# A change to a kernel

A Trainium2 kernel in raw Bass. Each change is traced through the code before it is run; then its result is given, and at the end why.

## The inputs

From the reference program:

~~~python
D_MODEL = 2048
BATCH = 1
SEQ = 256
DEPTH = 2
S5_WIDTH = D_MODEL // 2
S5_GROUP = 16
S5_GROUPS = S5_WIDTH // S5_GROUP
S5_STATE = 64
DA_HEADS = 8
DA_HEAD_DIM = 64
DA_V_DIM = 2 * DA_HEAD_DIM
DA_WIDTH = DA_HEADS * DA_V_DIM
E_IN = 2 * S5_WIDTH + 4 * DA_WIDTH
E_OUT = S5_WIDTH + DA_WIDTH
FOX_HEADS = 16
FOX_HEAD_DIM = D_MODEL // FOX_HEADS
FOX_WIDTH = FOX_HEADS * FOX_HEAD_DIM
O_IN = 4 * FOX_WIDTH + FOX_HEADS
Q_BLOCK = 128
N_EVEN = (DEPTH + 1) // 2
N_ODD = DEPTH // 2
EPS = 1e-6
kernel_name = "hybrid_s5_diffattn_fox_block"
~~~

The reference program's inputs, by name, type and shape:

~~~text
x: float32 [1, 256, 2048]
e_norm: float32 [1, 2048]
e_w_in: float32 [1, 2048, 6144]
e_w_out: float32 [1, 2048, 2048]
s5_lambda_re: float32 [1, 64, 64]
s5_lambda_im: float32 [1, 64, 64]
s5_log_dt: float32 [1, 64]
s5_b_re: float32 [1, 64, 64, 16]
s5_b_im: float32 [1, 64, 64, 16]
s5_c_re: float32 [1, 64, 16, 64]
s5_c_im: float32 [1, 64, 16, 64]
s5_d: float32 [1, 1024]
s5_w_glu: float32 [1, 1024, 1024]
s5_b_glu: float32 [1, 1024]
da_q_norm: float32 [1, 128]
da_k_norm: float32 [1, 128]
da_lambda_q1: float32 [1, 64]
da_lambda_k1: float32 [1, 64]
da_lambda_q2: float32 [1, 64]
da_lambda_k2: float32 [1, 64]
da_out_norm: float32 [1, 128]
o_norm: float32 [1, 2048]
o_w_in: float32 [1, 2048, 8208]
o_b_f: float32 [1, 16]
o_w_out: float32 [1, 2048, 2048]
fox_q_norm: float32 [1, 128]
fox_k_norm: float32 [1, 128]
~~~

## The kernel

This version passes the check below. Parts that the changes do not touch are left out, as marked.

~~~python
from contextlib import ExitStack
import math
import numpy as np
import concourse.bass as bass
from concourse import mybir
F32 = mybir.dt.float32
F32R = mybir.dt.float32r
I32 = mybir.dt.int32
ALU = mybir.AluOpType
ACT = mybir.ActivationFunctionType
AX = mybir.AxisListType
P = 128
# ... lines 13 to 16 left out
CW = 512
UK = 2
UNITS = KT // UK
RING = 4
LEAD, TLEAD = 3, 2
S5W = 1024
CT = S5W // P
GP = 32
HOP = 4
NCH = T // HOP
TB = 8
TH = TB // 2
DA_PAIRS = 4
# ... lines 30 to 43 left out
CH_Z = CH_DA + 2 * DA_PAIRS
# ... lines 45 to 50 left out
FREE_Z = FREE_DA + DA_PAIRS
# ... lines 52 to 100 left out
def build(nc, d, out_dram):
    ctx = ExitStack()
    with ctx:
        def sb(name, shape, dt=F32):
            return ctx.enter_context(nc.sbuf_tensor(name, shape, dt))
        def sem(name):
            return ctx.enter_context(nc.semaphore(name))
# ... lines 108 to 112 left out
        with nc.sbuf_tensor("early", [P, 4, CT * T], F32) as early:
# ... lines 114 to 118 left out
        scr = sb("scr", [P, SCR])
        con = sb("con", [P, CON])
        used = {"scr": 0, "con": 0}
        def carve(name, *shape, parts=P):
            buf = scr if name == "scr" else con
            n = int(np.prod(shape))
            at = used[name]
            used[name] += n
            assert used[name] <= (SCR if name == "scr" else CON), (name, used[name])
            v = buf[0:parts, at:at + n]
            if len(shape) == 2:
                v = v.rearrange("p (a b) -> p a b", a=shape[0])
            if len(shape) == 3:
                v = v.rearrange("p (a b c) -> p a b c", a=shape[0], b=shape[1])
            return v
        ident = carve("con", P)
# ... lines 135 to 195 left out
        wf = lamv.rearrange("p a b -> p (a b)").rearrange("p (k n) -> p k n", k=KT)
        f_sb = carve("scr", T, parts=32)
        nct = carve("scr", T, parts=16)
        nks = carve("scr", T)
        sel = carve("scr", 16)
        c_sb = carve("scr", NT, 16)
        ls = carve("scr", NT, 16)
        lsa = carve("scr", NT, 16)
        used["scr"] = main0
        glu_s = carve("scr", CT, T)
        used["scr"] = 0
        rows_e = carve("scr", P, parts=16)
        rows = carve("scr", P, parts=37)
        lamr_r = carve("scr", P, parts=GP)
        lami_r = carve("scr", P, parts=GP)
# ... lines 211 to 217 stand in the diff
        assert used["scr"] <= main0
        used["scr"] = main0
        flat = carve("scr", main1 - main0)
        tab_t = [x.rearrange("p r n -> p (r n)").rearrange("p (i c) -> p i c", i=TB) for x in prod]
        bt = [flat[:, 4096 + 512 * k:4608 + 512 * k].rearrange("p (a h) -> p a h", a=GP) for k in range(2)]
        ca_t, *cc = [flat[:, at:at + 640].rearrange("p (i k h) -> p i k h", i=TB, k=5) for at in (3072, 3840, 4480)]
        ba_t = [x.rearrange("p r n -> p (r n)").rearrange("p (i s h) -> p i s h", i=TB, s=HOP) for x in prod]
        phc = carve("scr", 4, GP + 2)
        with nc.sbuf_tensor("mg", [P, TB, NCH], F32) as mg:
            pass
        wf2 = sb("wf2", [P, KT, 32], F32R)
        nck = wf2.rearrange("p a b -> p (a b)").rearrange("p (h t) -> p h t", h=2)
        ones_r = sb("ones_r", [P, P], F32R)
        phr = sb("phr", [P, GP], F32R)
        ph_hi, ph_lo, mag_all, ph_all = (phc[:, k, 0:GP] for k in range(4))
# ... lines 233 to 239 left out
        bc_all = early[:, 1, :].rearrange("p (b f n) -> p b f n", b=DA_PAIRS, f=4)
        bank = [ctx.enter_context(nc.psum_tensor(f"bank{i}", [P, CW], F32)) for i in range(8)]
        acc = [bank[0:2], bank[2:4]]
        trb, scb, xb, yb = bank[4], bank[5], bank[6], bank[7]
# ... lines 244 to 251 left out
        rows_in, par_in, bc_in, s5_in, wf_in, res_in = (sem(n) for n in
            ("rows_in", "par_in", "bc_in", "s5_in", "wf_in", "res_in"))
# ... lines 254 to 260 left out
        c_ps_in, bc_b, bc_c, pw_done, zeros = (sem(n) for n in
            ("c_ps_in", "bc_b", "bc_c", "pw_done", "zeros"))
# ... lines 263 to 289 left out
        def fox_no(i, h):
            return FOX_HEADS * i + (2 * DA_PAIRS + h)
        def fox_score(i, h):
            return FOX_HEADS * i + (4 * DA_PAIRS + h)
# ... lines 294 to 301 left out
        def _(sp):
            def load(c, j, src):
                dst = raw[:, j % RING, :]
                if isinstance(c, int) and (c, j) == (0, 0):
                    sp.dma_start(dst[:, 0:CW], src[:, 0, :]).then_inc(raw_half, 16)
                    sp.dma_start(dst[:, CW:2 * CW], src[:, 1, :]).then_inc(raw_in[0], 32)
                elif len(src.shape) == 3:
                    sp.dma_start(dst.rearrange("p (k n) -> p k n", k=src.shape[1]), src).then_inc(raw_in[j % RING], 32)
                else:
                    dst = dst.rearrange("p (k b n) -> p k b n", k=UK, b=2)
                    for k in range(UK):
                        sp.dma_start(dst[:, k, :, :], src[:, k, :, :]).then_inc(raw_in[j % RING], 16)
            def chunk(c, cols, rot_kt=0):
                for j in range(UNITS):
                    src = cols(j)
# ... lines 317 to 319 left out
                    load(c, j, src)
            w_e, w_eo, w_o, w_oo, w_g = d["e_w_in"][0], d["e_w_out"][0], d["o_w_in"][0], d["o_w_out"][0], d["s5_w_glu"][0]
            def s5_cols(j):
                if c == 0:
                    q = slice(j * UK * P, (j + 1) * UK * P)
# ... lines 325 to 335 left out
            steps_of(w_e, 2 * S5W, S5W, CH_DA, DA_PAIRS)
# ... lines 337 to 339 left out
            sp.wait_ge(y_ps, DA_PAIRS)
# ... lines 341 to 358 left out
        def _(pe):
            def unit_ready(c, j):
                pe.wait_ge(lo_done, (c * UNITS) + (j + 1))
            def rows_unit(c, j, left, kts, pair, out=None):
# ... lines 363 to 368 left out
                for a, t in order:
# ... lines 370 to 376 left out
                    mm = nc.tensor.matmul(o, l_lo, w_hi, start=False, stop=last)
                    if end and (a, t) == (UK - 1, 0):
                        mm.then_inc(first_half, 1)
                mm.then_inc(unit_used, 1)
            def cols_unit(c, j, right, kt_of, banks, nk, width, late=False):
# ... lines 382 to 384 left out
                for a in range(nk):
# ... lines 386 to 392 left out
                    for n in range(width // P):
# ... lines 394 to 397 left out
                        w_hi, w_lo = wh[:, j % RING, at:at + P], wl[:, j % RING, at:at + P]
                        nc.tensor.matmul(o, w_hi, rh[:, kt, :], start=first and n % 2 == 0, stop=False, skip_group_check=True)
                        nc.tensor.matmul(o, w_hi, rl[:, kt, :], start=False, stop=False, skip_group_check=True)
                        mm = nc.tensor.matmul(o, w_lo, rh[:, kt, :], start=False, stop=last, skip_group_check=True)
                        if late and last and n == 3:
                            mm.then_inc(glu_half, 1)
                mm.then_inc(unit_used, 1)
            def chunk_start(pair, free):
                pe.wait_ge(acc_free[pair], free + 1)
            def qk_turn(a, h):
                if h == 0:
                    pe.wait_ge(qk_ready, 2 * a + 2)
                n = head_no(a, h)
                if a:
                    if h:
# ... lines 413 to 418 stand in the diff
                        at = b * T + h * HD
                        mm = nc.tensor.transpose(o[:, b * T + t * P:b * T + (t + 1) * P],
                                                 qk[:, t, at:at + HD], ident)
                mm.then_inc(qkt_ps, 1)
            def scores(a, h, comp):
                k = 2 * h + comp
                n = score_no(a, k)
                if comp == 0:
                    pe.wait_ge(qkt_sb, head_no(a, h) + 1)
                if k:
                    pe.wait_ge(sc_max, n)
                else:
                    pe.wait_ge(yt_lo, head_no(a, 0) + 1)
                for o, t, w in ((0, 1, T), (T, 0, P)):
                    mm = nc.tensor.matmul(scb[:, o:o + w], s_sb[:, 2 * h + comp, t * P:(t + 1) * P],
                                          qkt[:, h, 1, 0:w], start=True, stop=True)
                mm.then_inc(sc_ps, 1)
            def p_turn(a, h):
# ... lines 437 to 442 left out
                for b in range(3):
                    mm = nc.tensor.transpose(trb[:, b * P:(b + 1) * P],
                                             s_sb[:, 2 * h, b * P:(b + 1) * P], ident)
                mm.then_inc(pt_ps, 1)
# ... lines 447 to 459 left out
            def y_turn(a, h):
# ... lines 461 to 465 left out
                for t in range(NT):
                    mm = nc.tensor.transpose(o[:, t * P:(t + 1) * P], y_o[:, h, t, :], ident)
                mm.then_inc(yt_ps, 1)
# ... lines 469 to 482 left out
            def fox_qk_turn(i, h):
                n = fox_no(i, h)
                if h == 0:
                    pe.wait_ge(qk_ready, 4 * i + (2 * DA_PAIRS + 4))
# ... lines 487 to 489 left out
                for b, x in enumerate((q_f, k_f)):
                    for t in range(NT):
                        mm = nc.tensor.transpose(trb[:, b * T + t * P:b * T + (t + 1) * P],
                                                 x[:, t, h * HD:(h + 1) * HD], ident)
                mm.then_inc(qkt_ps, 1)
            def fox_scores(i, h):
# ... lines 496 to 498 left out
                for o, t, w in ((0, 1, T), (T, 0, P)):
                    nc.tensor.matmul(scb[:, o:o + w], qkt[:, h % 2, 0, t * P:(t + 1) * P],
                                     qkt[:, h % 2, 1, 0:w], start=True, stop=False)
                    mm = nc.tensor.matmul(scb[:, o:o + w], ones_r[:, :], nck[:, h % 2, 0:w],
                                          start=False, stop=True)
                mm.then_inc(sc_ps, 1)
            def fox_p_turn(i, h):
# ... lines 506 to 510 left out
                for b in range(3):
                    mm = nc.tensor.transpose(trb[:, b * P:(b + 1) * P], s_sb[:, h, b * P:(b + 1) * P], ident)
                mm.then_inc(pt_ps, 1)
# ... lines 514 to 523 left out
            def fox_y_turn(i, h):
                pe.wait_ge(y_ready, fox_no(i, h) + 2)
                pe.wait_ge(yt_lo, fox_no(i, h) + 1)
                for t in range(NT):
                    mm = nc.tensor.transpose(xb[:, t * P:(t + 1) * P], y_o[:, h % 2, t, :], ident)
                mm.then_inc(yt_ps, 1)
            def fox_early(i, s):
                if s in FOX_QKT:
                    fox_qk_turn(i, FOX_QKT[s])
                if s in FOX_SC:
                    fox_scores(i, FOX_SC[s])
                if s in FOX_PT:
                    fox_p_turn(i, FOX_PT[s])
            def fox_late(i, s, at_pv, at_pt, at_yt):
                if s in at_yt:
                    fox_y_turn(i, at_yt[s])
                if s in at_pv:
                    fox_values(i, at_pv[s])
                if s in at_pt:
                    fox_p_turn(i, at_pt[s])
# ... lines 544 to 550 stand in the diff
                    pe.wait_ge(qkt_sb, head_no(i, 1) + 1)
                    if i:
                        pe.wait_ge(x_read, 2 * i)
                else:
                    pe.wait_ge(xin_sb, 4 * i + (k - 1))
                o = (xb, yb)[k % 2]
                for e in range(2):
                    for r in range(2):
                        at = (2 * e + r) * P
                        mm = nc.tensor.transpose(o[:, at:at + P], ba[:, r, 2 * k + e, :], ident)
                mm.then_inc(t_ps, 1)
            def s5_near(i, h):
                pe.wait_ge(xin_sb, 4 * i + (3 + h))
                if h == 0:
                    pe.wait_ge(cc_done, 2 * i + 2)
                    pe.wait_ge(dd_done, i + 1)
                o = (xb, yb)[h]
                for e in range(TH):
# ... lines 569 to 572 left out
                    mm = nc.tensor.matmul(o[0:32, at:at + 16], ident[:, 32 * e:32 * e + 32],
                                          diag_d[:, h, :], start=False, stop=True)
                mm.then_inc(near_ps, 1)
            def s5_in_x(i, h):
# ... lines 577 to 581 left out
                for e in range(TH):
                    t = TH * h + e
                    for r in range(2):
                        at = r * (TH * NCH) + e * NCH
                        mm = nc.tensor.matmul(o[:, at:at + NCH], xin[:, t, r, :], u4[:, TB * i + t, :], start=True, stop=True)
                mm.then_inc(x_ps, 1)
# ... lines 588 to 593 left out
            def s5_out_y(i, h):
# ... lines 595 to 597 left out
                for e in range(TH):
                    t = TH * h + e
                    for r in range(2):
                        mm = nc.tensor.matmul(xb[:, t * NCH + 1:(t + 1) * NCH], ca[:, r, t, 32:32 + P],
                                              hst[h][:, r, e * NCH:(e + 1) * NCH - 1], start=False, stop=r == 1,
                                              skip_group_check=True)
                if h:
                    mm.then_inc(y_ps, 1)
            def s5(n, s):
                for i in range(DA_PAIRS):
# ... lines 608 to 624 left out
            nc.tensor.transpose(xb[:, 0:16], rows_e, ident[0:16, 0:16]).then_inc(prm_ps, 1)
            def tiles(b):
                pe.wait_ge(x_in[b], 16)
                if b >= 2:
                    pe.wait_ge(tile_lo, 2 * (b - 1))
                for e in range(2):
                    for t in range(NT):
                        kt = 2 * b + e
                        mm = nc.tensor.transpose(bank[4 + b % 2][:, e * T + t * P:e * T + (t + 1) * P],
                                                 res[:, t, kt * P:(kt + 1) * P], ident)
                mm.then_inc(tile_ps, 1)
            def parameters():
                pe.wait_ge(par_in, 16 * 12)
                pe.wait_ge(prm_ld, 1)
                nc.tensor.transpose(xb[:, 64:96], lamr_r, ident[0:GP, 0:GP])
                nc.tensor.transpose(xb[:, 96:128], lami_r, ident[0:GP, 0:GP])
                nc.tensor.transpose(xb[:, 160:197], rows, ident[0:37, 0:37])
                pe.wait_ge(prm_rows, 1)
                nc.tensor.transpose(xb[:, 128:160], ldt_r.rearrange("p a b -> p (a b)"), ident[0:GP, 0:GP])\
# ... lines 644 to 657 stand in the diff
                    nc.tensor.transpose(yb[:, 0:P], ident, ident)
            for b in range(TLEAD):
                tiles(b)
                if b == 0:
                    warm(6)
            for c in range(2):
                chunk_start(c, 0)
                for j in range(UNITS):
                    if c == 0:
                        pe.wait_ge(tile_lo, UK * (j + 1))
                    cols_unit(CH_S5 + c, j, (xh, xl), lambda a: UK * j + a, acc[c], UK, CW)
                    if c == 0 and j + TLEAD < UNITS:
                        tiles(j + TLEAD)
                    if c == 1 and j == 1:
                        pe.wait_ge(diag_done, 1)
                        nc.tensor.matmul(yb[:, 0:T], ones, rbc, start=True, stop=True).then_inc(rbc_ps, 1)
# ... lines 674 to 687 left out
            for i in range(DA_PAIRS):
                step(i, i == 0)
            for c in range(2):
                chunk_start(c, FREE_Z)
                for j in range(UNITS):
                    cols_unit(CH_Z + c, j, (xh, xl), lambda a: UK * j + a, acc[c], UK, CW)
                    s5(DA_PAIRS, c * UNITS + j)
                    attention(DA_PAIRS - 1, c * UNITS + j)
            glu_banks = [acc[0][0], acc[0][1], acc[1][0], acc[1][1]]
            pe.wait_ge(s5_lo, DA_PAIRS)
# ... lines 698 to 700 left out
            def x1_turn(n):
                pe.wait_ge(x1_done, 2 * (n + 1))
                if n == 0:
                    pe.wait_ge(yt_lo, 2 * DA_PAIRS + 1)
                for b in range(2):
                    o = bank[4 + 2 * (n % 2) + b]
                    if n >= 2:
                        pe.wait_ge(x1_lo, 4 * (n - 2) + 2 * b + 2)
                    for e in range(2):
                        for t in range(NT):
                            at = (2 * b + e) * P
                            mm = nc.tensor.transpose(o[:, e * T + t * P:e * T + (t + 1) * P],
                                                     x1_st[n % 2][:, t, at:at + P], ident)
                    mm.then_inc(x1_ps, 1)
            for n in range(4):
                if n:
                    pe.wait_ge(glu_sig, CT)
                if n == 3:
                    pe.wait_ge(x1_done, 4)
                for j in range(UNITS):
                    if n == 0 and j == 0:
                        pe.wait_ge(yt_lo, 2 * DA_PAIRS + 1)
# ... lines 723 to 728 left out
            def fox_gates():
                pe.wait_ge(wf_lo, 1)
                for kt in range(KT):
                    for x, first, last in ((xh, kt == 0, False), (xl, False, kt == KT - 1)):
                        mm = nc.tensor.matmul(yb[0:32, 0:T], wf2[:, kt, :], x[:, kt, :], start=first, stop=last)
                mm.then_inc(f_ps, 1)
            def fox_turn():
                pe.wait_ge(f_sbuf, 1)
                for t in range(NT):
                    mm = nc.tensor.transpose(yb[:, 400 + 32 * t:432 + 32 * t], f_sb[:, t * P:(t + 1) * P], ident[0:32, 0:32])
                mm.then_inc(f_tps, 1)
# ... lines 740 to 793 left out
        def split_hi(act, c, j):
# ... lines 795 to 798 left out
            nc.scalar.activation(wh[:, j % RING, :], raw[:, j % RING, :], ACT.Copy).then_inc(hi_done, 1)
# ... lines 800 to 803 left out
            nc.vector.tensor_tensor(wl[:, j % RING, :], raw[:, j % RING, :],
                                    wh[:, j % RING, :].bitcast(F32), ALU.subtract).then_inc(lo_done, 1)
        @block.scalar
        def _(act):
            link = act_link.inc
            def bc(src, n):
                return src.rearrange("(a n) -> a n", a=1).to_broadcast([P, n])
            act.dma_start(rows_e, d["e_norm"][0].rearrange("(a n) -> a n", n=P)).then_inc(rows_in, 16)
            small = [(rows[at:at + n, :], d[name][0].rearrange("(a n) -> a n", n=P), par_in) for at, name, n in
                     ((0, "o_norm", 16), (16, "s5_d", 8), (24, "s5_b_glu", 8), (32, "da_q_norm", 1),
                      (33, "da_k_norm", 1), (34, "fox_q_norm", 1), (35, "fox_k_norm", 1), (36, "da_out_norm", 1))]
            small += [(lamr_r, d["s5_lambda_re"][0].rearrange("(a b) p -> a (b p)", b=2), par_in),
                      (lami_r, d["s5_lambda_im"][0].rearrange("(a b) p -> a (b p)", b=2), par_in),
                      (ldt_in, d["s5_log_dt"][0].rearrange("(a b) -> a b", b=2), par_in),
                      (bf, bc(d["o_b_f"][0], 16), par_in)]
            matrices = [(b_n[:, at, :, :], d[name][0].rearrange("(a b) p h -> (b p) a h", b=2), s5_in)
# ... lines 820 to 827 stand in the diff
                    kt = 2 * b + e
                    nc.scalar.activation(xh[:, kt, :], bank[4 + b % 2][:, e * T:(e + 1) * T],
                                         ACT.Copy, scale=e_col[:, kt:kt + 1]).then_inc(tile_hi, 1)
            def squares(t):
                nc.scalar.activation(junk, res[:, t, :], ACT.Square, accum_out=ssq[:, t:t + 1]).then_inc(ssq_done, 1)
                act.wait_ge(ssq_done, t + 1)
            act.wait_ge(prm_ps, 1)
            nc.scalar.activation(e_col, xb[:, 0:16], ACT.Copy).then_inc(prm_ld, 1)
            act.wait_ge(prm_ld, 1)
            tiles_up(0)
            act.wait_ge(raw_half, 16)
            nc.scalar.activation(wh[:, 0, 0:CW], raw[:, 0, 0:CW], ACT.Copy).then_inc(hi_half, 1)
            act.wait_ge(raw_in[0], 32)
            nc.scalar.activation(wh[:, 0, CW:2 * CW], raw[:, 0, CW:2 * CW], ACT.Copy).then_inc(hi_done, 1)
            tiles_up(1)
            for j in range(1, LEAD):
                split_hi(act, 0, j)
            def chunk_tokens(half, k):
                act.wait_ge(acc_free[half], 2)
                s, q = k // 4, k % 4
                src = uz[32 * q:32 * q + 32, 4 * half:4 * half + 4, :].rearrange("p k (c s) -> p k c s", s=HOP)
                dst = u4[32 * s:32 * s + 32, 16 * half:16 * half + 16, :].rearrange("p (k q) c -> p k q c", q=4)
# ... lines 850 to 859 stand in the diff
                nc.scalar.activation(cos_t[:, half, :], sin_t[:, half, :], ACT.Abs).then_inc(tab_abs, 1)
                nc.scalar.activation(sin_t[:, half, :], sin_t[:, half, :], ACT.Sin, scale=SIN_SCALE)
                act.wait_ge(tab_abs, k + 1)
                nc.scalar.activation(cos_t[:, half, :], cos_t[:, half, :], ACT.Sin, scale=-SIN_SCALE, bias=half_pi)\
                    .then_inc(tab_done, 1)
            def s5_turned(i, k):
                act.wait_ge(t_ps, 4 * i + (k + 1))
                if k == 0:
                    act.wait_ge(x_ps, 2 * i)
                nc.scalar.activation(xin[:, 2 * k:2 * k + 2, :, :].rearrange("p i r n -> p (i r n)"), (xb, yb)[k % 2][:, :],
                                     ACT.Copy).then_inc(xin_sb, 1)
            def s5_near(i, h):
                act.wait_ge(near_ps, 2 * i + (h + 1))
                if h == 0:
                    act.wait_ge(y_ps, i) if i else act.wait_ge(zeros, 2)
                    act.wait_ge(group_done, 1)
                src = (xb, yb)[h][0:32, 0:256].rearrange("p (i k c) -> p i k c", i=TH, k=HOP)
                for s in range(HOP):
                    dst = near[32 * s:32 * s + 32, TH * h:TH * h + TH, :].rearrange("p i (k g c) -> p i k g c", k=HOP, g=2)
                    for g in range(2):
                        ins = nc.scalar.activation(dst[:, :, HOP - 1 - s:HOP, g, :], src[:, :, 0:s + 1, :], ACT.Copy,
                                                   scale=of_group[0:32, g:g + 1])
                ins.then_inc(near_sb, 1)
            def s5_pad(i, r):
# ... lines 884 to 886 left out
                for g in range(2):
                    at = slice(64 * g, 64 * g + 64)
                    dst = ca[at, r, :, :].rearrange("p i (k h) -> p (i k) h", k=5)[:, :, 16 * g:16 * g + 16]
                    ins = nc.scalar.activation(dst, cc[r][at].rearrange("p i k h -> p (i k) h"), ACT.Copy)
                if r:
                    ins.then_inc(ca_done, 1)
            def s5_gelu(i, k):
                act.wait_ge(y_ps, i + 1)
                src = xb[32 * k:32 * k + 32, :].rearrange("p (k q c) -> p k q c", k=2, q=4)
                for q in range(4):
                    dst = uz[32 * q:32 * q + 32, 2 * i:2 * i + 2, :].rearrange("p k (c s) -> p k c s", s=HOP)
                    ins = nc.scalar.activation(dst[:, :, :, k], src[:, :, q, :], ACT.Gelu_apprx_tanh)
                ins.then_inc(gelu_done, 1)
            def s5_high(i):
                act.wait_ge(gelu_done, HOP * i + HOP)
                nc.scalar.activation(yh[:, 2 * i:2 * i + 2, :], uz[:, 2 * i:2 * i + 2, :], ACT.Copy).then_inc(s5_hi, 1)
            def s5(n, s):
                for i in range(DA_PAIRS):
# ... lines 905 to 920 left out
            def params(c, j):
                if (c, j) == (1, 3):
                    act.wait_ge(prm_ps, 2)
                    nc.scalar.activation(colp[:, 16:53], xb[:, 160:197], ACT.Copy).then_inc(prm_ld, 1)
# ... lines 925 to 927 left out
                if (c, j) == (1, 6):
                    act.wait_ge(prm_ang, 2)
                    nc.scalar.activation(mag_all, prm[4], ACT.Exp, scale=float(HOP))
                    nc.scalar.activation(prm[9], prm[4], ACT.Exp).then_inc(prm_exp, 1)
                    act.wait_ge(lambda_done, 1)
                    nc.scalar.activation(lt[:, 2:4], lt[:, 0:2], ACT.Exp).then_inc(prm_exp, 1)
                    act.wait_ge(prm_ang, 3)
                    nc.scalar.activation(prm[11], prm[10], ACT.Sin, scale=SIN_SCALE).then_inc(prm_trig, 1)
                    nc.scalar.activation(prm[13], prm[10], ACT.Abs).then_inc(prm_trig, 1)
                    act.wait_ge(prm_trig, 2)
                    nc.scalar.activation(prm[12], prm[13], ACT.Sin, scale=-SIN_SCALE, bias=half_pi).then_inc(prm_trig, 1)
            for c in range(2):
                for j in range(UNITS):
                    if c == 0 and j + TLEAD < UNITS:
                        tiles_up(j + TLEAD)
                    split_hi(act, c, j + LEAD)
                    if c == 0:
                        for dst, src, arrived in small[2 * j:2 * j + 2]:
                            act.dma_start(dst, src).then_inc(arrived, 16)
# ... lines 947 to 954 stand in the diff
                            for k in (2 * j - 6, 2 * j - 5):
                                chunk_tokens(k // 16, k % 16)
# ... lines 957 to 964 stand in the diff
            def qk_out(i):
                act.wait_ge(unit_used, i * (2 * UNITS) + (UNITS * (CH_DA + 1) + 1))
                if not (isinstance(i, int) and i == 0):
                    act.wait_ge(qkt_ps, i * 2)
                nc.scalar.activation(qk[:, 0, :], acc[0][0][:, :], ACT.Copy, scale=r_tok[:, 0:1])
                nc.scalar.activation(qk[:, 1, :], acc[0][1][:, :], ACT.Copy, scale=r_tok[:, 1:2]).then_inc(acc_free[0], 1)
            def qk_square(i, t):
                first = isinstance(i, int) and i == 0
                act.wait_ge(acc_free[0], i + (FREE_DA + 2))
                if t or not first:
                    act.wait_ge(qk_ss, i * NT + t)
                if t == 0 and not first:
                    act.wait_ge(p_ready, i * 2)
                nc.scalar.activation(s_sb[:, 1:4:2, 0:T], qk[:, t, :].rearrange("p (a b) -> p a b", a=2), ACT.Square)\
                    .then_inc(qk_sq, 1)
            def v_out_of(i):
# ... lines 981 to 983 left out
                for t in range(NT):
                    ins = nc.scalar.activation(vz[:, t, 0:T], acc[1][t][:, 0:T], ACT.Copy, scale=r_tok[:, t:t + 1])
                ins.then_inc(v_out, 1)
            def z_out(i):
                act.wait_ge(v_out, i + 1)
                for t in range(NT):
                    ins = nc.scalar.activation(vz[:, t, T:2 * T], acc[1][t][:, T:2 * T], ACT.Silu, scale=r_tok[:, t:t + 1])
                ins.then_inc(acc_free[1], 1)
            def qkt_out(a, h):
                act.wait_ge(qkt_ps, head_no(a, h) + 1)
                o = (trb, yb)[h]
                for c in range(2):
                    nc.scalar.activation(s_sb[:, 2 * h + c, 0:T], o[:, 0:T], ACT.Copy, scale=g_half[:, c:c + 1])
                nc.scalar.activation(qkt[:, h, 1, :], o[:, T:2 * T], ACT.Copy, scale=g_qk[0][:, 1:2]).then_inc(qkt_sb, 1)
# ... lines 998 to 1004 left out
            def pt_out(a, h):
                n = head_no(a, h)
                act.wait_ge(pt_ps, n + 1)
                nc.scalar.activation(p_t[:, h, :], trb[:, 0:3 * P], ACT.Copy).then_inc(pt_sb, 1)
            def out_squares(a, h):
                act.wait_ge(pv_ps, head_no(a, h) + 1)
                for t in range(NT):
                    ins = nc.scalar.activation(y_o[:, h, t, :], scb[:, t * P:(t + 1) * P], ACT.Square, scale=HD ** -0.5,
                                               accum_out=sso[:, 2 * h + t:2 * h + t + 1])
                ins.then_inc(pv_ssq, 1)
            def yt_out(a, h):
# ... lines 1016 to 1018 left out
                nc.scalar.activation(yh[:, bass.ds(kt, 1), :], (trb, scb)[h][:, 0:T].rearrange("p (a t) -> p a t", a=1), ACT.Copy,
                                     scale=g_dao).then_inc(yt_hi, 1)
# ... lines 1021 to 1054 left out
            def fox_out(i, c):
# ... lines 1056 to 1065 left out
                for t in range(NT):
                    ins = nc.scalar.activation(x[:, t, :], acc[c % 2][t][:, :], ACT.Silu if c == 3 else ACT.Copy,
                                               scale=r[:, t:t + 1])
                ins.then_inc(acc_free[c % 2], 1)
            def fox_square(i, b, t):
                if t == 0:
                    act.wait_ge(acc_free[b], 2 * i + (FREE_FOX + 2))
                act.wait_ge(qk_ss, 4 * i + (2 * DA_PAIRS + 2 * b + t - 1))
                nc.scalar.activation(sq[:, t, :], (q_f, k_f)[b][:, t, :], ACT.Square).then_inc(qk_sq, 1)
            def fox_cols(i, h):
# ... lines 1076 to 1078 left out
                nc.scalar.activation(cq[:, 2 * (h % 2):2 * (h % 2) + 2].rearrange("p (a b) -> p a b", b=1),
                                     c_sb[:, :, bass.ds(place(act, FOX_HEADS * i + h), 1)], ACT.Copy).then_inc(fox_cq, 1)
            def fox_qkt_out(i, h):
# ... lines 1082 to 1085 left out
                for b in range(2):
                    ins = nc.scalar.activation(qkt[:, h % 2, b, :], trb[:, b * T:(b + 1) * T], ACT.Copy,
                                               scale=g_qk[1][:, b:b + 1])
# ... lines 1089 to 1096 left out
            def fox_pt_out(i, h):
                act.wait_ge(pt_ps, fox_no(i, h) + 1)
                act.wait_ge(pv_ps, fox_no(i, h) - 1)
                nc.scalar.activation(p_t[:, h % 2, :], trb[:, 0:3 * P], ACT.Copy).then_inc(pt_sb, 1)
            def fox_yt_out(i, h):
                act.wait_ge(yt_ps, fox_no(i, h) + 1)
                kt = place(act, FOX_HEADS * i + h)
                nc.scalar.activation(yh[:, bass.ds(kt, 1), :], xb[:, 0:T].rearrange("p (a t) -> p a t", a=1), ACT.Copy)\
# ... lines 1105 to 1129 left out
            for i in range(DA_PAIRS):
                step(i, i == 0, setup if i == 0 else None)
            for s in range(2 * UNITS):
                s5(DA_PAIRS, s)
                attention(DA_PAIRS - 1, s)
# ... lines 1135 to 1139 left out
            def glu_up(n):
                act.wait_ge(glu_y, n + 1)
                nc.scalar.activation(yh[:, n, :], uz[:, n, :], ACT.Copy).then_inc(glu_hi, 1)
            nc.scalar.activation(junk2, half_pi, ACT.Sigmoid)
            for n in range(CT):
# ... lines 1145 to 1150 left out
            def x1_up(n):
                for e in range(4):
# ... lines 1153 to 1155 left out
                    nc.scalar.activation(xh[:, kt, :], bank[4 + 2 * (n % 2) + e // 2][:, e % 2 * T:(e % 2 + 1) * T],
                                         ACT.Copy, scale=o_col[:, kt:kt + 1]).then_inc(x1_hi, 1)
# ... lines 1158 to 1173 left out
            def side(s):
                if s == 0:
                    x1_up(3)
                if s == 2:
                    act.wait_ge(wf_in, 16)
                    nc.scalar.activation(wf2[:, :, 0:16], wf, ACT.Copy).then_inc(wf_hi, 1)
                if s == 8:
                    act.wait_ge(f_ps, 1)
                    nc.scalar.activation(f_sb, yb[0:32, 0:T], ACT.Copy).then_inc(f_sbuf, 1)
                if s == 10:
# ... lines 1184 to 1186 left out
                    nc.scalar.activation(lsa, lsa, ACT.Exp, scale=-1.0).then_inc(f_abs, 1)
# ... lines 1188 to 1190 left out
                if s == 13:
                    act.wait_ge(c_ps, 1)
                    nc.scalar.activation(c_sb, yb[:, 64:96].rearrange("p (a b) -> p a b", a=2), ACT.Copy).then_inc(c_done, 1)
# ... lines 1194 to 1216 left out
        def _(dve):
# ... lines 1218 to 1227 left out
            def tiles_low(b):
                dve.wait_ge(tile_hi, 2 * b + 2)
                for e in range(2):
                    kt = 2 * b + e
                    v.scalar_tensor_tensor(out=xl[:, kt, :], in0=bank[4 + b % 2][:, e * T:(e + 1) * T],
# ... lines 1233 to 1235 left out
            for half, done, then in ((0, hi_half, lo_half), (1, hi_done, lo_done)):
                at = slice(half * CW, (half + 1) * CW)
# ... lines 1238 to 1242 left out
            def diagonal():
                dve.wait_ge(r_done, 1)
                dve.wait_ge(pool_const, 1)
                for t in range(NT):
                    ins = v.tensor_scalar(rbc[:, t * P:(t + 1) * P], ident, r_tok[:, t:t + 1], None, ALU.mult)
# ... lines 1248 to 1296 left out
                link(v.tensor_tensor(ki, ki, den, ALU.mult))
            def powers():
                pr, pi = pw[:, 0, :, :], pw[:, 1, :, :]
                v.memset(pr[:, 0, :], 1.0)
                v.memset(pi[:, 0, :], 0.0)
                for k in (1, 2):
                    r, i = pr[:, k, :], pi[:, k, :]
                    v.tensor_tensor(t1, r, r, ALU.mult)
                    v.tensor_tensor(t2, i, i, ALU.mult)
                    link(v.scalar_tensor_tensor(out=pi[:, 2 * k, :], in0=r, scalar=2.0, in1=i, op0=ALU.mult, op1=ALU.mult))
                    link(v.tensor_tensor(pr[:, 2 * k, :], t1, t2, ALU.subtract))
                v.tensor_tensor(t1, pr[:, 1, :], pr[:, 2, :], ALU.mult)
                v.tensor_tensor(t2, pi[:, 1, :], pi[:, 2, :], ALU.mult)
                v.tensor_tensor(n, pr[:, 1, :], pi[:, 2, :], ALU.mult)
                link(v.tensor_tensor(a, pi[:, 1, :], pr[:, 2, :], ALU.mult))
# ... lines 1312 to 1318 stand in the diff
                for f, (y, z), op in ((0, (br, bi), ALU.subtract), (1, (bi, br), ALU.add)):
                    v.tensor_tensor(bt[0], y, wide(kr), ALU.mult)
                    link(v.tensor_tensor(bt[1], z, wide(ki), ALU.mult))
                    link(v.tensor_tensor(bc_all[:, :, f, :], *(x.rearrange("p (b i) h -> p b (i h)", b=DA_PAIRS) for x in bt), op))
                v.memset(junk1[:, 0:1], 0.0).then_inc(bc_b, 1)
            def gains():
                dve.wait_ge(bc_in, 16 * 4)
                dve.wait_ge(prm_ld, 2)
                v.tensor_scalar(g_qk[0][:, 0:1], g_qk[0][:, 0:1], 64 ** -0.5, None, ALU.mult)
                v.tensor_scalar(g_qk[1][:, 0:1], g_qk[1][:, 0:1], float(HD) ** -0.5, None, ALU.mult)
                v.tensor_reduce(ident16, ident.rearrange("p (a h) -> p h a", h=16), AX.X, ALU.add)
                link(v.tensor_reduce(quarter, ident.rearrange("p (a h) -> p a h", h=16), AX.X, ALU.add))
                v.tensor_reduce(of_group, quarter.rearrange("p (q g) -> p g q", g=2), AX.X, ALU.add).then_inc(group_done, 1)
                link(v.memset(g_half, 0.0))
                for c in range(2):
                    rows_of = slice(64 * c, 64 * c + 64)
# ... lines 1335 to 1345 left out
            def angles(k, part):
                batch = slice(TB * k, TB * k + TB)
                every = steps.rearrange("p (i c) -> p i c", i=1).to_broadcast([P, TB, NCH])
                def wide(x):
                    return x[:, batch].rearrange("p (i c) -> p i c", c=1).to_broadcast([P, TB, NCH])
                (hi, lo), near_, w = tab_t, cos_t[:, batch, :], sin_t[:, batch, :]
                if part == 0:
                    if k == 0:
                        dve.wait_ge(steps_done, 1)
                    v.tensor_tensor(near_, every, wide(ph_all), ALU.mult)
                    v.tensor_tensor(hi, every, wide(ph_hi), ALU.mult)
                    link(v.tensor_tensor(lo, every, wide(ph_lo), ALU.mult))
                else:
                    link(v.tensor_scalar(near_, near_, MAGIC, None, ALU.add))
                    link(v.scalar_tensor_tensor(out=w, in0=near_, scalar=-MAGIC, in1=hi, op0=ALU.add, op1=ALU.subtract))
                    link(v.tensor_tensor(w, lo, w, ALU.subtract))
                    v.tensor_scalar(w, w, 0.5, -0.5, ALU.min, ALU.max).then_inc(tab_ang, 1)
            def s5_far(i, r):
# ... lines 1364 to 1370 stand in the diff
                    x = bc_all[:, i, 2 + f, :].rearrange("p (i k h) -> p i k h", k=1, h=16).to_broadcast([P, TB, 5, 16])
                    y = pw[:, k, :, a_].rearrange("p k (i h) -> p i k h", h=1).to_broadcast([P, TB, 5, 16])
                    return v.tensor_tensor(o, x, y, ALU.mult)
                times(cc[r], r, 0)
                link(times(ca_t, 1 - r, 1))
                flat_of = "p i k h -> p (i k h)"
                v.tensor_tensor(cc[r].rearrange(flat_of), cc[r].rearrange(flat_of), ca_t.rearrange(flat_of),
                                ALU.subtract if r else ALU.add).then_inc(cc_done, 1)
                dve.wait_ge(cc_done, 2 * i + (r + 1))
            def s5_hold(i):
                x = mag_all[:, TB * i:TB * i + TB].rearrange("p (i c) -> p i c", c=1).to_broadcast([P, TB, NCH])
                y = later.rearrange("p (i c) -> p i c", i=1).to_broadcast([P, TB, NCH])
                link(v.tensor_tensor(mg[:, :, :], x, y, ALU.mult))
            def s5_powers(i, r):
                a_ = slice(TB * i, TB * i + TB)
                def times(o, f, k):
                    x = bc_all[:, i, f, :].rearrange("p (i s h) -> p i s h", s=1, h=16).to_broadcast([P, TB, HOP, 16])
                    y = pw[:, k, 0:HOP, a_].rearrange("p s (i h) -> p i s h", h=1).to_broadcast([P, TB, HOP, 16])
# ... lines 1389 to 1395 left out
                for g in range(2):
                    at = slice(64 * g, 64 * g + 64)
# ... lines 1398 to 1409 left out
            def tables_of(i, h):
                at = slice(TB * i + TH * h, TB * i + TH * h + TH)
                return [x[:, at, :].rearrange("p (r i) c -> p r (i c)", r=1).to_broadcast([P, 2, TH * NCH])
# ... lines 1413 to 1445 left out
            def s5_low(i):
                dve.wait_ge(s5_hi, i + 1)
                at = slice(2 * i, 2 * i + 2)
                v.tensor_tensor(yl[:, at, :], uz[:, at, :], yh[:, at, :].bitcast(F32), ALU.subtract).then_inc(s5_lo, 1)
            def s5(n, s):
                for i in range(DA_PAIRS):
# ... lines 1452 to 1470 left out
            def log_steps():
                dve.wait_ge(par_in, 16 * 12)
                v.tensor_copy(ldt_r, ldt_in.rearrange("p (a b) -> p a b", b=1).to_broadcast([GP, 2, 64])).then_inc(prm_rows, 1)
            def cols_out(c, at):
                dve.wait_ge(unit_used, UNITS * (c + 1) + 1)
                for half in range(2):
                    o = acc[c % 2][half][:, :].rearrange("p (a t) -> p a t", a=2)
                    ins = v.tensor_tensor(uz[:, at + 2 * half:at + 2 * half + 2, :], o,
                                          rbc.rearrange("p (a t) -> p a t", a=1).to_broadcast([P, 2, T]), ALU.mult)
# ... lines 1480 to 1501 left out
            def qk_norm(i, t):
# ... lines 1503 to 1506 left out
                v.tensor_tensor(x, x, rn.to_broadcast([P, n, 64]), ALU.mult).then_inc(qk_ready, 1)
# ... lines 1508 to 1527 left out
            def head_out(a, h):
# ... lines 1529 to 1531 left out
                scale = rno[:, 2 * h:2 * h + 2]
                for t in range(NT):
                    ins = v.scalar_tensor_tensor(out=y_o[:, h, t, :], in0=scb[:, t * P:(t + 1) * P],
                                                 scalar=scale[:, t:t + 1], in1=vz[:, t, T + h * HD:T + (h + 1) * HD],
# ... lines 1536 to 1574 left out
            def fox_squares(i, b, t):
                m = 4 * (2 * b + t)
                dve.wait_ge(qk_sq, 4 * i + (2 * DA_PAIRS + 2 * b + t + 1))
# ... lines 1578 to 1597 left out
            def fox_head_out(i, h):
# ... lines 1599 to 1602 left out
                scale = rec[:, 2 * h:2 * h + 2]
                link(v.reciprocal(scale, lsum[:, 2 * h:2 * h + 2]))
                for t in range(NT):
                    ins = v.scalar_tensor_tensor(out=y_o[:, h % 2, t, :], in0=yb[:, t * P:(t + 1) * P],
                                                 scalar=scale[:, t:t + 1], in1=z_f[:, t, h * HD:(h + 1) * HD],
# ... lines 1608 to 1628 left out
            for i in range(DA_PAIRS):
                step(i, i == 0)
            for s in range(2 * UNITS):
                s5(DA_PAIRS, s)
                attention(DA_PAIRS - 1, s)
                split_lo(dve, CH_Z + s // UNITS, s % UNITS + LEAD)
                if s % UNITS == UNITS - 1:
                    cols_out(CH_Z + s // UNITS, CT + 4 * (s // UNITS))
            for j in range(UNITS):
                split_lo(dve, CH_GLU, j + LEAD)
            def glu_mul(n):
# ... lines 1640 to 1642 left out
                v.tensor_tensor(glu_s[:, n, :], glu_s[:, n, :], uz[:, CT + n, :], ALU.mult).then_inc(glu_y0, 1)
# ... lines 1644 to 1648 left out
            def x1_low(n):
                for e in range(4):
                    kt = 4 * n + e
                    dve.wait_ge(x1_hi, 2 * (kt // 2) + 2)
                    v.scalar_tensor_tensor(out=xl[:, kt, :],
                                           in0=bank[4 + 2 * (n % 2) + e // 2][:, e % 2 * T:(e % 2 + 1) * T],
# ... lines 1655 to 1680 left out
            def side(s):
# ... lines 1682 to 1700 left out
                if s == 14:
                    link(v.memset(nks, 0.0))
                    v.tensor_copy(ones_r[:, :], ones)
                    v.tensor_tensor(sel, ident[:, 0:16], ident[:, 32:48], ALU.add)
# ... lines 1705 to 1741 left out
        def _(pool):
# ... lines 1743 to 1746 left out
            link(g.memset(ident, 0.0))
            link(g.affine_select(out=ident, in_=ident, compare_op=ALU.not_equal, fill=1.0, base=0,
# ... lines 1749 to 1771 left out
            def qk_norm(i, t):
                n = CW // 64
                pool.wait_ge(qk_ss, i * NT + (t + 1))
                at = slice(t * n, (t + 1) * n)
                g.tensor_tensor(rnn[:, at], ssn[:, at], expo[:, at], ALU.pow).then_inc(qk_rn, 1)
            def fox_norm(i, b, t):
                m = 4 * (2 * b + t)
                pool.wait_ge(qk_ss, 4 * i + (2 * DA_PAIRS + 2 * b + t + 1))
# ... lines 1780 to 1782 left out
                g.tensor_tensor(x, x, rn.to_broadcast([P, 4, HD]), ALU.mult).then_inc(qk_ready, 1)
# ... lines 1784 to 1787 left out
            def step(i):
                if i:
                    out_norm(i - 1, 0)
                if i < DA_PAIRS:
# ... lines 1792 to 1794 left out
                if i < DA_PAIRS:
                    qk_norm(i, 1)
            g.memset(keep[:, 0:3584], 0.0).then_inc(zeros, 1)
            for i in range(DA_PAIRS + 1):
# ... lines 1799 to 1816 left out
_INS = ["x", "e_norm", "e_w_in", "e_w_out", "s5_lambda_re", "s5_lambda_im", "s5_log_dt", "s5_b_re", "s5_b_im",
        "s5_c_re", "s5_c_im", "s5_d", "s5_w_glu", "s5_b_glu", "da_q_norm", "da_k_norm", "da_lambda_q1",
# ... lines 1819 to 1835 left out
~~~

## The check

Each version is built for the chip and then run in the instruction-level simulator with its race detector on. The run must end, and the outputs must be finite and agree with the reference within bounds. A version can fail by a data race, a semaphore race, a deadlock, NaN or inf, wrong values, a read of memory that it has not written, or a refusal by the build. The simulator fills memory that was never written with NaN and refuses most reads of bytes that still belong to an earlier tile.

## Change 1, to the kernel above

~~~diff
--- before.py
+++ after.py
@@ -211,7 +211,7 @@
         ldt_r = carve("scr", 2, 64, parts=GP)
         ldt_in = carve("scr", 2, parts=GP)
         b_n = carve("scr", 2, GP, 16)
-        c_n = carve("scr", 2, CT, 64)
+        c_n = carve("scr", 2, CT, 2 * 64).rearrange("p r a (g n) -> p r a g n", g=2)
         prm = [carve("scr", GP) for _ in range(20)]
         iot = carve("scr", 5 * P)
         junk = uz[:, 0:CT, :].rearrange("p a t -> p (a t)")
@@ -413,6 +413,8 @@
                         pe.wait_ge(x_read, 2 * a)
                     else:
                         pe.wait_ge(yt_lo, n)
+                else:
+                    pe.wait_ge(bc_c, 4)
                 o = (trb, yb)[h]
                 for b in range(2):
                     for t in range(NT):
@@ -544,7 +546,7 @@
             def s5_turn(i, k):
                 if k == 0:
                     pe.wait_ge(ba_done, i + 1)
-                    pe.wait_ge(bc_c, 2)
+                    pe.wait_ge(bc_c, 4)
                     if i:
                         pe.wait_ge(gelu_done, HOP * i)
                 elif k == 1:
@@ -644,14 +646,13 @@
                     .then_inc(prm_ps, 1)
             def c_turn(k):
                 if k == 0:
-                    pe.wait_ge(s5_in, 16 * 4)
+                    pe.wait_ge(s5_in, 16 * 6)
                     pe.wait_ge(prm_ang, 1)
                     pe.wait_ge(rbc_done, 1)
-                of = ident.rearrange("p (q g h) -> p g q h", q=4, g=2)
-                for g in range(2):
-                    for a in range(CT // 2 * (k % 2), CT // 2 * (k % 2 + 1)):
-                        mm = nc.tensor.matmul(bank[4 + k // 2][64 * g:64 * g + 64, 64 * a:64 * a + 64],
-                                              c_n[:, k // 2, a, :], of[:, g], start=True, stop=True)
+                for e in range(CT // 2):
+                    a = CT // 2 * (k % 2) + e
+                    mm = nc.tensor.transpose(bank[4 + k][:, e * P:(e + 1) * P],
+                                             c_n[:, k // 2, a, :, :].rearrange("p g n -> p (g n)"), ident)
                 mm.then_inc(c_ps_in, 1)
             def warm(n):
                 for k in range(n):
@@ -820,8 +821,8 @@
                       for at, name in ((0, "s5_b_re"), (1, "s5_b_im"))]
             small += [(lamv[:, k, :], bc(d[name][0], 64), bc_in) for k, name in
                       enumerate(("da_lambda_q1", "da_lambda_k1", "da_lambda_q2", "da_lambda_k2"))]
-            matrices += [(c_n[:, at, :, :], d[name][0].rearrange("(a b) h p -> (b h) a p", b=8), s5_in)
-                      for at, name in ((0, "s5_c_re"), (1, "s5_c_im"))]
+            matrices += [(c_n[:, at, :, g, :], d[name][0].rearrange("(a b) h p -> (b h) a p", b=8), s5_in)
+                      for at, name in ((0, "s5_c_re"), (1, "s5_c_im")) for g in range(2)]
             def tiles_up(b):
                 act.wait_ge(tile_ps, b + 1)
                 for e in range(2):
@@ -850,10 +851,14 @@
                 ins = nc.scalar.activation(dst[:, :, q, :], src[:, :, :, HOP - 1 - s], ACT.Copy)
                 if k == 15:
                     ins.then_inc(u4_done, 1)
-            def c_out(r):
-                act.wait_ge(c_ps_in, 2 * r + 2)
-                nc.scalar.activation(bc_all[:, :, 2 + r, :], bank[4 + r][:, :].rearrange("p (b n) -> p b n", b=DA_PAIRS),
-                                     ACT.Copy, scale=1.0 if r == 0 else -1.0).then_inc(bc_c, 1)
+            def c_out(k):
+                act.wait_ge(c_ps_in, k + 1)
+                for g in range(2):
+                    at = slice(64 * g, 64 * g + 64)
+                    src = bank[4 + k][at, :].rearrange("p (b i g h) -> p b i g h", b=2, g=2, h=16)[:, :, :, g, :]
+                    dst = bc_all[at, 2 * (k % 2):2 * (k % 2) + 2, 2 + k // 2, :].rearrange("p b (i h) -> p b i h", h=16)
+                    ins = nc.scalar.activation(dst, src, ACT.Copy, scale=1.0 if k < 2 else -1.0)
+                ins.then_inc(bc_c, 1)
             def table(k):
                 half = slice(TB * k, TB * k + TB)
                 act.wait_ge(tab_ang, k + 1)
@@ -947,8 +952,8 @@
                         if 5 <= j < 5 + NT:
                             squares(j - 5)
                     else:
-                        if j % 2 == 0:
-                            dst, src, arrived = matrices[j // 2]
+                        if j < 6:
+                            dst, src, arrived = matrices[j]
                             act.dma_start(dst, src).then_inc(arrived, 16)
                         params(c, j)
                         if j >= 3:
@@ -957,8 +962,8 @@
             def setup(s):
                 for k in (10 + 2 * s, 11 + 2 * s) if s < 6 else (16 + s,):
                     chunk_tokens(k // 16, k % 16)
-                if s in (6, 8):
-                    c_out((s - 6) // 2)
+                if 5 <= s < 9:
+                    c_out(s - 5)
             def gate():
                 act.wait_ge(acc_free[1], FREE_FOX + 1)
                 nc.scalar.activation(uz[:, CT:2 * CT, :], uz[:, CT:2 * CT, :], ACT.Silu).then_inc(silu_done, 1)
@@ -1312,7 +1317,7 @@
                 v.tensor_tensor(pr[:, 3, :], t1, t2, ALU.subtract)
                 link(v.tensor_tensor(pi[:, 3, :], n, a, ALU.add))
             def b_blocks():
-                dve.wait_ge(s5_in, 16 * 4)
+                dve.wait_ge(s5_in, 16 * 6)
                 def wide(x):
                     return x.rearrange("p (a b) -> p a b", b=1).to_broadcast([P, GP, 16])
                 br, bi = b_n[:, 0, :, :], b_n[:, 1, :, :]
@@ -1364,7 +1369,7 @@
                 if r == 0 and i:
                     dve.wait_ge(y_ps, i)
                 if r == 0 and not i:
-                    dve.wait_ge(bc_c, 2)
+                    dve.wait_ge(bc_c, 4)
                     dve.wait_ge(zeros, 2)
                 a_ = slice(TB * i, TB * i + TB)
                 def times(o, f, k):
~~~

### Trace

1. Hunks in order.
 - `c_n` grows from [P, 2, 8, 64] to [P, 2, 8, 2, 64], 1024 more words in `scr`; `prm` and `iot` move up by that.
 - `qk_turn` gains `else: pe.wait_ge(bc_c, 4)` for a = 0.
 - `s5_turn` waits `bc_c` 4 in place of 2.
 - `c_turn` waits `s5_in` 96, drops the selector matmuls into banks 4 and 5, and transposes into `bank[4 + k]`, banks 4 to 7.
 - `matrices` gets four C loads in place of two.
 - `c_out(k)` takes k = 0..3, with two activations each.
 - The issue of `matrices` moves to j = 0..5.
 - `setup` calls `c_out` at s = 5..8.
 - `b_blocks` waits `s5_in` 96; `s5_far` waits `bc_c` 4.

2. Space. The early carve sums to 5·128 + 2 + 1024 + 2048 + 640 + 640 = 4994 words, against 3970 before. `assert used["scr"] <= main0` judges it; main0 is set in left-out lines. What the moved `prm` and `iot` share bytes with later is also decided there. The shown part gives no contradiction: `flat` and `glu_s` start at main0, above the early area. This stays open.

3. Shape of `c_n`. `carve("scr", 2, CT, 2 * 64)` returns p a b c with sizes 128, 2, 8, 128; the rearrange splits the last into g = 2, n = 64. `c_n[:, at, :, g, :]` is [128, 8, 64] with step 128. The source `(a b) h p -> (b h) a p` with b = 8 gives 128 partitions, a = 8, p = 64, so the shapes agree. g = 0 and g = 1 receive the same matrix in disjoint columns, so all 256 words of each (r, a) pair are written.

4. Is any list index out of range? `matrices` holds two B loads and then four C loads, six in all; `j < 6` uses 0..5. Each adds 16, so `s5_in` ends at 96. Both printed waits, `c_turn` and `b_blocks`, ask for exactly 96. The Trainium skill (DMA: Bandwidth & Descriptors) says only the full count shows that all the data has landed, and that a partial count may mix transfers. A wait at the total of all six avoids that trap.

5. Does the wait at 96 stall PE? The last load is issued by Activation at (1, 5); formerly it was (1, 6). Activation needs nothing of `c_turn` to reach it that it did not need before. The requirement comes one unit earlier, so no cycle arises here.

6. Values. Old: out row 64g + n, column 64a + 16q + h, was `c_n` at partition 32q + 16g + h. New: transposing `(g n)` puts `c_n[p, r, a, g, n]` at row 64g + n, column 128e + p, with a = 4(k % 2) + e.
 - k = 0, e = 0, q = 0: row 64 + n, columns 16..31 hold partitions 16..31, which g = 1 wants. The source view `(b i g h)` with b = 2, h = 16 has i = 8, column 256b + 32i + 16g + h; `[:, :, :, g, :]` on rows 64..127 picks b = 0, i = 0, g = 1, columns 16..31. Agrees.
 - k = 1, e = 3, q = 2: a = 7, column 384 + 64 + 16g + h = 448 + 16g + h, so b = 1, i = 6. It goes to pair 2 + 1 = 3, place 16·6 + h = 96 + h. Old: 64·7 + 32 + h = 480 + h = 3·128 + 96 + h. Agrees.
 - k = 3: r = 1, pairs 2 and 3, field 2 + 3 // 2 = 3, scale -1.0. k = 2 likewise has -1.0 and k < 2 has 1.0, as r had.
 The four calls cover pairs 0..3 for fields 2 and 3, on both partition halves.

7. Operand legality. Each transpose reads a contiguous [128, 128] F32 slice with `ident` and writes 512 bytes; four fill one 2 KiB bank. `c_out` reads PSUM and writes SBUF in 4-byte elements at the same partitions, with partition plus three dims. Nothing is refused on what is printed.

8. Banks 6 and 7 are new to `c_turn`. Who else still holds them?
 - `yb`: `warm(6)` ran earlier on PE. The `ones` by `rbc` product writes `yb[:, 0:T]` at c = 1, j = 1, and is read elsewhere; `pe.wait_ge(rbc_done, 1)` stands in `c_turn` at k = 0. The line that increments it is left out, but its name and the product's use make it the evacuation.
 - `xb`: `parameters()` writes columns 64 to 196. Activation copies `xb[:, 160:197]` at (1, 3); the vector side reads the lambda and dt columns in left-out lines, guarded by `pe.wait_ge(prm_ang, 1)`.
 The copy at (1, 3) needs its own order. Loads that `c_turn` awaits are issued by Activation at (1, 5), but issue is not completion. However, `split_hi(act, 1, 7)` at j = 4 follows the copy on Activation, which is strictly FIFO, and its `hi_done` feeds `lo_done`, for which `unit_ready` makes PE wait. Whether PE passes that unit before `c_turn(2)` depends on the call site, lines 674 to 687, left out. `prm_ang` may give the order too.

9. Evacuation against reuse of banks 4 to 7. `c_out(k)` waits `c_ps_in >= k + 1`, raised on the last transpose of call k. TensorE completes in order, so the four blocks are in. PE writes next bank 4 + k + 1 while Activation reads bank 4 + k: different banks, no collision of the kind the PSUM page warns of.
 Next users: `qk_turn(0, 0)` takes `trb` and `qk_turn(0, 1)` takes `yb`; both now wait `bc_c` 4, since the `else` pairs with `if a:`. `s5_turn(0, 0)` takes `xb`, behind `bc_c` 4, and every later user on PE (`s5_near`, `s5_out_y`, scores) stands behind these. A filler `warm` in a left-out line could write `yb` between, but none is printed.

10. Can the waits for 4 deadlock? Activation reaches s = 8 of `setup` in step 0, where the old second `c_out` also ran. The total is now four increments, at s = 5, 6, 7, 8; the third waiter `s5_far` asks 4 as well. The last increment comes at the same place as before. `attention(DA_PAIRS - 1, s)` after the steps shows that some head turns run past their own step, and `qk_turn(0, h)` likely follows. No new cycle is visible.

11. `ins.then_inc(bc_c, 1)` hangs on the second of two activations; the first finishes ahead on the FIFO engine. `b_blocks` writes fields 0 and 1 of `bc_all`, `c_out` writes 2 and 3, so the bytes are disjoint. `s5_far` reads `bc_all[:, i, 2 + f, :]` only after 4.

12. Weighing. The layout agrees by number, counts match 96 and 4, and every printed user of the added banks is guarded. The riskiest access is the transposes of k = 2 and 3 into `xb` and `yb`, closed at the front by `prm_ang`/`rbc_done` and at the back by the waits for `bc_c` 4. What remains is the aliasing behind the larger `c_n` and the hidden call site. The forecast is a pass, with a data race as the next possibility.

Verdict before the run: it passes the check (chance of passing: 77 in 100).

### Result

The version passed the check.

## Why change 1 passed

A near version was refused by the build:

~~~text
AssertionError: matmul: the stationary operand (lhsT) lowers to [[13192, 128], [0, 2], [1, 64]], which must be a [K, M] pattern with exactly one free dimension (got 3 dims including the partition dim); slice or rearrange lhsT so its free dims merge (the compiler back end: "RHS AP can only have one free dimension")
  line 358, in build: @block.tensor
  line 689, in _: step(i, i == 0)
  line 686, in step: c_turn(s - 4)
  line 654, in c_turn: mm = nc.tensor.transpose(bank[4 + k][:, e * P:(e + 1) * P], both, ident)
~~~

From that version to this one (the hunks that bear on the fault; 2 others are left out):

~~~diff
--- before.py
+++ after.py
@@ -212,5 +212,5 @@
         ldt_in = carve("scr", 2, parts=GP)
         b_n = carve("scr", 2, GP, 16)
-        c_n = carve("scr", 2, CT, 64)
+        c_n = carve("scr", 2, CT, 2 * 64).rearrange("p r a (g n) -> p r a g n", g=2)
         prm = [carve("scr", GP) for _ in range(20)]
         iot = carve("scr", 5 * P)
@@ -647,10 +647,11 @@
             def c_turn(k):
                 if k == 0:
-                    pe.wait_ge(s5_in, 16 * 4)
+                    pe.wait_ge(s5_in, 16 * 6)
                     pe.wait_ge(prm_ang, 1)
                     pe.wait_ge(rbc_done, 1)
                 for e in range(CT // 2):
-                    both = c_n[:, k // 2, CT // 2 * (k % 2) + e, :].rearrange("p (g n) -> p g n", g=1).to_broadcast([P, 2, 64])
-                    mm = nc.tensor.transpose(bank[4 + k][:, e * P:(e + 1) * P], both, ident)
+                    a = CT // 2 * (k % 2) + e
+                    mm = nc.tensor.transpose(bank[4 + k][:, e * P:(e + 1) * P],
+                                             c_n[:, k // 2, a, :, :].rearrange("p g n -> p (g n)"), ident)
                 mm.then_inc(c_ps_in, 1)
             def warm(n):
@@ -821,6 +822,6 @@
             small += [(lamv[:, k, :], bc(d[name][0], 64), bc_in) for k, name in
                       enumerate(("da_lambda_q1", "da_lambda_k1", "da_lambda_q2", "da_lambda_k2"))]
-            matrices += [(c_n[:, at, :, :], d[name][0].rearrange("(a b) h p -> (b h) a p", b=8), s5_in)
-                      for at, name in ((0, "s5_c_re"), (1, "s5_c_im"))]
+            matrices += [(c_n[:, at, :, g, :], d[name][0].rearrange("(a b) h p -> (b h) a p", b=8), s5_in)
+                      for at, name in ((0, "s5_c_re"), (1, "s5_c_im")) for g in range(2)]
             def tiles_up(b):
                 act.wait_ge(tile_ps, b + 1)
~~~

The easiest place to break is the transpose in `c_turn`. Its data operand is the stationary one. The build's message states the rule: the stationary operand must be a [K, M] pattern with exactly one free dimension.

The near version passed `both`, a `to_broadcast([P, 2, 64])` view of a 64-column slice. It lowered to [[13192, 128], [0, 2], [1, 64]]. A step of 0 cannot merge with the inner run, so the build stopped at the first `c_turn` call that it traced.

This version stores both copies. `c_n` has g with step 64 and n with step 1, so `c_n[:, k // 2, a, :, :].rearrange("p g n -> p (g n)")` merges into one run of 128. The stored copies come from the two loads `for g in range(2)` into `c_n[:, at, :, g, :]`. With two B loads and four C loads, `s5_in` ends at 16·6 = 96, the value for which `c_turn` waits. The DMA page says that only the full count shows all data landed.

The transposes now reach `bank[4]` to `bank[7]`. The next printed users of `trb` and `yb` wait in `qk_turn`, and that of `xb` in `s5_turn`, each by `pe.wait_ge(bc_c, 4)`.

On a chip. No chip run of this version is shown, and a pass in the simulator leaves that open.

The trace in hindsight. The forecast was right. Step 7 decided it with "a contiguous [128, 128] F32 slice", though it did not name the one-free-dimension rule; steps 4, 6 and 9 close counts, layout and bank reuse.

Step 3 is false in "all 256 words of each (r, a) pair": each (r, a) holds 2·64 = 128 words per partition, and both halves are written.

Steps 2, 8, 9 and 10 rested on left-out lines: main0, the `c_turn` call site, the unseen `warm` calls and the place of the head turns. The message shows `c_turn(s - 4)` inside `step`, called from `step(i, i == 0)`, which the code places after the chunk 1 units, so step 8's copy of `xb` is ordered. The pass settles step 2's aliasing for the checker.

To carry over. When a change feeds a new view to a TensorE transpose or matmul as the stationary operand, reduce it to [step, count] pairs and check that its free dims merge into one; a step-0 broadcast in front of an inner run does not. If the copies are stored instead, recount the loads against every wait on their semaphore.
